# A change to a kernel

A Trainium2 kernel in Tile. Each change is traced through the code before it is run; then its result is given, and at the end why.

## The inputs

From the reference program:

~~~python
D_MODEL = 1024
BATCH = 1
SEQ = 512
DEPTH = 2
MLA_HEADS = 8
MLA_NOPE = 64
MLA_ROPE = 32
MLA_V = 64
Q_LORA = 384
KV_LORA = 256
ROPE_BASE = 10000.0
DSA_HEADS = 8
DSA_DIM = 64
IDX_HEADS = 8
IDX_DIM = 32
TOPK_MAX = 256
D_MIX = MLA_HEADS * MLA_V + DSA_HEADS * DSA_DIM
N_EXPERTS = 16
N_GROUPS = 4
EXPERTS_PER_GROUP = N_EXPERTS // N_GROUPS
TOP_K_EXPERTS = 2
GROUP_SCORE_K = 2
D_FF_EXPERT = 512
ALPHA = (2.0 * DEPTH) ** 0.25
BETA = (8.0 * DEPTH) ** -0.25
Q_BLOCK = 128
LN_EPS = 1e-5
RMS_EPS = 1e-6
SPLIT_SIZES = (Q_LORA, KV_LORA, MLA_ROPE, DSA_HEADS * DSA_DIM, DSA_DIM, DSA_DIM,
               IDX_HEADS * IDX_DIM, IDX_DIM, IDX_HEADS)
SPLIT_POINTS = tuple(int(v) for v in np.cumsum(SPLIT_SIZES)[:-1])
IN_COLS = int(sum(SPLIT_SIZES))
DSA_V_START = int(sum(SPLIT_SIZES[:5]))
kernel_name = 'hybrid_mla_dsa_grouped_moe_deepnorm'
_drawn_inputs = setup_inputs
def setup_inputs(seed: int = 0) -> dict:
    key = jax.random.key(seed)
    ks = jax.random.split(key, 20)
    f32 = jnp.float32
    nrm = lambda k, shape, s: jax.random.normal(k, shape, f32) * s
    col_scale = np.ones((IN_COLS,), np.float32)
    col_scale[DSA_V_START:DSA_V_START + DSA_DIM] = BETA
    w_in = nrm(ks[1], (DEPTH, D_MODEL, IN_COLS), D_MODEL ** -0.5) * jnp.asarray(col_scale)
    return {
        'x': jax.random.normal(ks[0], (BATCH, SEQ, D_MODEL), f32),
        'w_in': w_in,
        'q_norm_g': 1.0 + nrm(ks[2], (DEPTH, Q_LORA), 0.02),
        'w_q_up': nrm(ks[3], (DEPTH, Q_LORA, MLA_HEADS * (MLA_NOPE + MLA_ROPE)), Q_LORA ** -0.5),
        'kv_norm_g': 1.0 + nrm(ks[4], (DEPTH, KV_LORA), 0.02),
        'w_uk': nrm(ks[5], (DEPTH, KV_LORA, MLA_HEADS * MLA_NOPE), KV_LORA ** -0.5),
        'w_uv': nrm(ks[6], (DEPTH, KV_LORA, MLA_HEADS * MLA_V), BETA * KV_LORA ** -0.5),
        'w_o': nrm(ks[7], (DEPTH, D_MIX, D_MODEL), BETA * D_MIX ** -0.5),
        'ln1_g': 1.0 + nrm(ks[8], (DEPTH, D_MODEL), 0.02),
        'ln1_b': nrm(ks[9], (DEPTH, D_MODEL), 0.02),
        'router_w': nrm(ks[10], (D_MODEL, N_EXPERTS), D_MODEL ** -0.5),
        'router_bias': nrm(ks[11], (N_EXPERTS,), 0.01),
        'w_gate': nrm(ks[12], (DEPTH, N_EXPERTS, D_MODEL, D_FF_EXPERT), BETA * D_MODEL ** -0.5),
        'w_up': nrm(ks[13], (DEPTH, N_EXPERTS, D_MODEL, D_FF_EXPERT), BETA * D_MODEL ** -0.5),
        'w_down': nrm(ks[14], (DEPTH, N_EXPERTS, D_FF_EXPERT, D_MODEL), BETA * D_FF_EXPERT ** -0.5),
        'ln2_g': 1.0 + nrm(ks[15], (DEPTH, D_MODEL), 0.02),
        'ln2_b': nrm(ks[16], (DEPTH, D_MODEL), 0.02),
    }
def setup_inputs(seed=0):
    import zlib
    import numpy as np
    out = dict(_drawn_inputs(seed))
    spreads = {}
    factors = {'q_norm_g': 8.0, 'kv_norm_g': 8.0, 'router_bias': 3.895}
    for name, (base, spread) in spreads.items():
        noise = np.random.default_rng([zlib.crc32(name.encode()), seed]).standard_normal(out[name].shape)
        drawn = base * np.exp(spread * noise) if base else spread * noise
        out[name] = __import__('jax').numpy.asarray(drawn.astype(out[name].dtype))
    for name, factor in factors.items():
        out[name] = (out[name] * factor).astype(out[name].dtype)
    return out
~~~

## The kernel

This version passes the check below.

~~~python
import numpy as np
from contextlib import ExitStack
import concourse.bass as bass
import concourse.tile as tile
from concourse import mybir
from concourse._compat import with_exitstack
F32 = mybir.dt.float32
BF = mybir.dt.bfloat16
F16 = mybir.dt.float16
F32R = mybir.dt.float32r
I32 = mybir.dt.int32
AF = mybir.ActivationFunctionType
OP = mybir.AluOpType
AX = mybir.AxisListType
L, T, D = 2, 512, 1024
NT = T // 128
NE, FF = 16, 512
ALPHA = (2.0 * L) ** 0.25
CAP = 128
BIG = 1e30
NU4, NU5, NXG, NBIG, NHL = 10, 2, 2, 6, 4
POOL_EVERY = 4
LOWER = 1500
SC_MLA = 96.0 ** -0.5
SC_IDX = 32.0 ** -0.5
SC_IW = 8.0 ** -0.5
T_S, T_IQ, T_DKV, T_KVA, T_QA, T_DQ = 0, 1, 3, 4, 6, 9
N_COLT = 13
_C = {}
_off = 0
for _n, _w in (("id", 128), ("cte", 512), ("cto", 512), ("cm", 512), ("dist", 512),
               ("d0", 128), ("rik", 128), ("rkr", 128), ("rdk", 128), ("ones", 128),
               ("lt", 16), ("gw", 16), ("slot", 128), ("tok2", 4), ("slope", 8)):
    _C[_n] = (_off, _w)
    _off += _w
NCONST = _off
def make_rows():
    t = np.arange(128)[:, None] + 128 * np.arange(NT)[None, :] - 512
    return np.stack([t, 2 * t], axis=1)[..., None].repeat(NE, -1).reshape(128, 2 * NT * NE)
def make_consts():
    c = np.zeros((128, NCONST), np.float32)
    def put(name, a):
        o, w = _C[name]
        c[:, o:o + w] = a
    p = np.arange(128)[:, None]
    j = np.arange(128)[None, :]
    half = 16
    inv = (np.float32(10000.0) ** (-np.arange(half, dtype=np.float32) / np.float32(half))).astype(np.float32)
    ang = (np.arange(T, dtype=np.float32)[None, :] * inv[:, None]).astype(np.float32)
    cos = np.cos(ang).astype(np.float32)
    sin = np.sin(ang).astype(np.float32)
    cos2 = np.concatenate([cos, cos])
    sin2 = np.concatenate([-sin, sin])
    one = np.ones((64, T), np.float32)
    put("id", np.eye(128))
    put("cte", np.concatenate([one, cos2, sin2]))
    put("cto", np.concatenate([cos2, sin2, one]))
    base = p - (np.arange(512)[None, :] - 384)
    put("cm", np.where(base >= 0, 0.0, BIG))
    put("dist", base)
    put("d0", np.where(p >= j, p - j, 1e33))
    put("rik", p == (j % 32))
    put("rkr", (p == 64 + j % 32) | (p == 96 + j % 32))
    put("rdk", p == (j % 64))
    put("ones", 1.0)
    lt = (np.arange(4)[None, :] < np.arange(4)[:, None]).astype(np.float32)
    put("lt", np.broadcast_to(lt.reshape(1, 16), (128, 16)))
    put("gw", np.broadcast_to(np.tile(4.0 - np.arange(4), 4)[None], (128, 16)))
    put("slot", np.broadcast_to(np.arange(128)[None, :] + 1.0, (128, 128)))
    put("tok2", 2 * (p + 128 * np.arange(4)[None, :]))
    put("slope", np.broadcast_to(2.0 ** -(np.arange(8) + 1.0), (128, 8)))
    return c
@with_exitstack
def block_kernel(ctx, tc, xT0, x0, win, wqk, wuv, wo, gvec, lnp, rw, rb, wgu, wdn, consts, stripd, rowsd, out):
    nc = tc.nc
    PS = bass.MemoryType.PSUM
    cst = ctx.enter_context(tc.tile_pool(name="cst", bufs=1))
    big = ctx.enter_context(tc.tile_pool(name="big", bufs=NBIG))
    hlp = ctx.enter_context(tc.tile_pool(name="hlp", bufs=NHL))
    sl = ctx.enter_context(tc.tile_pool(name="sl", bufs=1))
    sm = ctx.enter_context(tc.tile_pool(name="sm", bufs=2))
    psp = ctx.enter_context(tc.tile_pool(name="psp", bufs=1, space=PS))
    drm = ctx.enter_context(tc.tile_pool(name="drm", bufs=1, space=bass.MemoryType.DRAM))
    cn = cst.tile([128, NCONST], F32, name="cn")
    strip = cst.tile([128, 512], BF, name="strip")
    gv = cst.tile([128, L, 21], F32, name="gv")
    rwt = cst.tile([128, 8, NE], F32, name="rwt")
    rbt = cst.tile([128, NE], F32, name="rbt")
    rv = cst.tile([128, 2, NT * NE], F16, name="rv")
    def C(name, a=0, b=None):
        o, w = _C[name]
        return cn[:, o + a:o + (w if b is None else b)]
    ident = C("id")
    def load_consts():
        nc.sync.dma_start(gv, gvec)
        nc.sync.dma_start(cn, consts)
        nc.sync.dma_start(strip, stripd)
        nc.sync.dma_start(rwt, rw)
        nc.sync.dma_start(rv.rearrange("p c m -> p (c m)"), rowsd)
        nc.sync.dma_start(rbt, bass.AP(tensor=rb.tensor, offset=rb.offset, ap=[[0, 128], [1, NE]]))
    XG = [cst.tile([128, D], F32, name=f"xg{i}") for i in range(NXG)]
    for t in XG:
        nc.gpsimd.memset(t, 0.0)
    def u4(name, dt=F32):
        return sl.tile([128, 1024], dt, name=name, tag="u4", bufs=NU4)
    def u4p(name, dt=F32):
        t = u4(name, dt)
        return t[:, :512], t[:, 512:]
    def u5(name):
        return sl.tile([128, 1280], F32, name=name, tag="u5", bufs=NU5)
    def ps(tag):
        return psp.tile([128, 512], F32, name=tag, bufs={"mm": 4, "tr": 2, "pv": 2}[tag])
    def bigt(dt=F32):
        return big.tile([128, 4096], dt, name="big")
    nlo = [0]
    def lo_part(lo, src, hi, sbuf):
        nlo[0] += 1
        e = nc.gpsimd if sbuf and nlo[0] % POOL_EVERY == 0 else nc.vector
        e.tensor_sub(lo, src, hi.bitcast(F32))
    def split(hi, lo, src, sbuf=False):
        nc.scalar.copy(hi, src)
        lo_part(lo, src, hi, sbuf)
    def granule(raw, g):
        t = hlp.tile([128, 2, 1024], F32R, name="hl")
        split(t[:, 0], t[:, 1], raw[:, g * 1024:(g + 1) * 1024], True)
        return t[:, 0], t[:, 1]
    def rsqrt(v, n, tag):
        h = sm.tile([128, n], I32, name=tag + "h")
        nc.vector.tensor_scalar(h, v.bitcast(I32), 1, None, op0=OP.logical_shift_right)
        z = sm.tile([128, n], F32, name=tag + "y")
        nc.vector.tensor_scalar(z.bitcast(I32), h, -1.0, float(0x5f3759df), op0=OP.mult, op1=OP.add)
        for it in range(3):
            a = sm.tile([128, n], F32, name=tag + "a")
            if n == 1:
                nc.vector.scalar_tensor_tensor(a, z, v, z, op0=OP.mult, op1=OP.mult)
            else:
                nc.vector.tensor_mul(a, z, z)
                nc.vector.tensor_mul(a, a, v)
            z2 = sm.tile([128, n], F32, name=tag + "y")
            if it < 2:
                nc.vector.scalar_tensor_tensor(z2, a, (3.0, 12.0)[it], z, op0=OP.subtract, op1=OP.mult)
            else:
                nc.vector.tensor_scalar(a, a, -1.0 / 8192, 3.0 / 32, op0=OP.mult, op1=OP.add)
                nc.vector.tensor_mul(z2, z, a)
            z = z2
        return z
    def layer_norm(z, s0, s1, g, b, out):
        nm = sm.tile([128, 1], F32, name="lnm")
        nc.vector.tensor_scalar(nm, s0, s1, -1.0 / D, op0=OP.add, op1=OP.mult)
        q = sm.tile([128, 1], F32, name="lnq")
        jk = u4("jk")
        nc.scalar.activation(jk, z, AF.Square, bias=nm, accum_out=q)
        nc.vector.scalar_tensor_tensor(out, z, nm, g, op0=OP.add, op1=OP.mult)
        v = sm.tile([128, 1], F32, name="lnv")
        nc.vector.tensor_scalar(v, q, 1.0 / D, 1e-5, op0=OP.mult, op1=OP.add)
        r = rsqrt(v, 1, "ln")
        nc.vector.scalar_tensor_tensor(out, out, r, b, op0=OP.mult, op1=OP.add)
        return nm, r
    def transpose4(src, c0):
        p = ps("tr")
        for k in range(4):
            nc.tensor.transpose(p[:, k * 128:(k + 1) * 128], src[:, c0 + k * 128:c0 + (k + 1) * 128], ident)
        return p
    def ln_params(l, i):
        r = []
        for k in (2 * i, 2 * i + 1):
            t = u4("lnp")
            a = lnp[l, k]
            nc.sync.dma_start(t, bass.AP(tensor=a.tensor, offset=a.offset, ap=[[0, 128], [1, D]]))
            r.append(t)
        return r
    xdr = [drm.tile([T, D], F32, name=f"xdr{l}") for l in range(L)]
    ydr = [drm.tile([2 * T, D], F32, name=f"ydr{l}") for l in range(L)]
    x1d = drm.tile([T, D], F32, name="x1d")
    def mm3(p, wh, wl, xh, xl, first, last):
        n = len(wh)
        for k in range(n):
            nc.tensor.matmul(p, wh[k], xh[k], start=(first and k == 0), stop=False)
            nc.tensor.matmul(p, wh[k], xl[k], start=False, stop=False)
        for k in range(n):
            nc.tensor.matmul(p, wl[k], xh[k], start=False, stop=(last and k == n - 1))
    def load_win(l, s, wraw):
        w = bigt()
        n = min(4, N_COLT - 4 * s) * 1024
        nc.sync.dma_start(w[:, :n], win[l, :, 4 * s * 1024:4 * s * 1024 + n])
        wraw[s] = w
    def attention(l, xh, xl, wraw, x_dram):
        xh = xh.rearrange("p (k t) -> p k t", k=8)
        xl = xl.rearrange("p (k t) -> p k t", k=8)
        def raw(s):
            if s not in wraw:
                load_win(l, s, wraw)
            return wraw[s]
        def proj(ct):
            th, tl = granule(raw(ct // 4), ct % 4)
            if ct + 2 < N_COLT:
                raw((ct + 2) // 4)
            wh = [th[:, k * 128:(k + 1) * 128] for k in range(8)]
            wl = [tl[:, k * 128:(k + 1) * 128] for k in range(8)]
            p = ps("mm")
            mm3(p, wh, wl, [xh[:, k, :] for k in range(8)], [xl[:, k, :] for k in range(8)], True, True)
            return p
        ke, ko = u4p("ke")
        p = proj(T_S)
        S, SR = u4p("S")
        nc.scalar.copy(S, p)
        nc.vector.tensor_mul(SR[64:128], p[64:128], C("cte")[64:128])
        iq = u4p("iq")
        for i in range(2):
            p = proj(T_IQ + i)
            nc.scalar.copy(iq[i], p)
        p = proj(T_DKV)
        dkv, sq2 = u4p("dkv")
        nc.scalar.copy(dkv, p)
        ik4, dk2 = u4p("kk")
        p = ps("mm")
        nc.tensor.matmul(p, C("rik"), S, start=True, stop=True)
        nc.scalar.copy(ik4, p)
        p = ps("mm")
        nc.tensor.matmul(p, C("rkr")[64:128], SR[64:128], start=True, stop=True)
        nc.scalar.copy(ke[64:128], p[64:128])
        nc.scalar.copy(ko[0:64], p[0:64])
        p = ps("mm")
        nc.tensor.matmul(p, C("rdk"), dkv, start=True, stop=True)
        nc.scalar.copy(dk2, p)
        dvt = sm.tile([128, NT, 64], F32, name="dvt", bufs=1)
        iwt = sm.tile([128, NT, 8], F32, name="iwt", bufs=1)
        p = transpose4(dkv, 0)
        nc.scalar.copy(dvt, p.rearrange("p (a b) -> p a b", a=NT)[:, :, 64:128])
        p = transpose4(S, 0)
        nc.scalar.activation(iwt, p.rearrange("p (a b) -> p a b", a=NT)[:, :, 32:40], AF.Copy, scale=SC_IW)
        DDt = u4("dd")
        DD3 = sm.tile([128, 128], F32, name="dd3", bufs=1)
        DD = [[C("d0")], [DDt[:, 0:256]], [DDt[:, 256:640]], [DDt[:, 640:1024], DD3]]
        for i in range(1, NT):
            n = 128 * (i + 1)
            acc, work = u4p("aw")
            rel = None
            for h in range(8):
                p = ps("mm")
                b = 32 * (h % 4)
                nc.tensor.matmul(p[:, :n], iq[h // 4][b:b + 32, i * 128:(i + 1) * 128], ik4[b:b + 32, :n],
                                 start=True, stop=True)
                if h % 2 == 0:
                    rel = u4p("rel")
                r = rel[h % 2]
                nc.scalar.activation(r[:, :n], p[:, :n], AF.Relu, scale=SC_IDX)
                w = iwt[:, i, h:h + 1]
                if h == 0:
                    nc.vector.scalar_tensor_tensor(acc[:, :n], r[:, :n], w, C("cm", 384 - 128 * i),
                                                   op0=OP.mult, op1=OP.subtract)
                else:
                    nc.vector.scalar_tensor_tensor(acc[:, :n], r[:, :n], w, acc[:, :n],
                                                   op0=OP.mult, op1=OP.add)
            keep = tc.cur_priority
            tc.cur_priority = keep + LOWER
            src = acc
            for _ in range(16):
                m8 = sm.tile([128, 8], F32, name="m8")
                nc.vector.max(m8, src[:, :n])
                nc.vector.match_replace(work[:, :n], m8, src[:, :n], -3e38)
                src = work
            nc.vector.tensor_tensor(work[:, :n], work[:, :n], acc[:, :n], op=OP.is_equal)
            o = 0
            for dd in DD[i]:
                w = dd.shape[1]
                nc.vector.scalar_tensor_tensor(dd, work[:, o:o + w], 1e33,
                                               C("dist", 384 - 128 * i + o, 384 - 128 * i + o + w),
                                               op0=OP.mult, op1=OP.add)
                o += w
            tc.cur_priority = keep
        kvg = u4p("kvg")
        sqk = u4p("sqk")
        for i in range(2):
            p = proj(T_KVA + i)
            nc.scalar.activation(kvg[i], p, AF.Copy, scale=gv[:, l, 3 + i:4 + i])
            nc.scalar.activation(sqk[i], p, AF.Square)
        nc.gpsimd.tensor_add(sqk[0], sqk[0], sqk[1])
        qg01 = u4p("qg01")
        qg2, dgt = u4p("qg2")
        qg = [qg01[0], qg01[1], qg2]
        sqq = list(u4p("sqq")) + [sq2]
        for i in range(3):
            p = proj(T_QA + i)
            nc.scalar.activation(qg[i], p, AF.Copy, scale=gv[:, l, i:i + 1])
            nc.scalar.activation(sqq[i], p, AF.Square)
            if i:
                nc.gpsimd.tensor_add(sqq[0], sqq[0], sqq[i])
        p = ps("pv")
        for j, q in enumerate((sqk[0], sqq[0])):
            for t in range(NT):
                nc.tensor.matmul(p[:, j * 4 + t:j * 4 + t + 1], q[:, t * 128:(t + 1) * 128], C("ones", 0, 1),
                                 start=True, stop=True)
        ms = sm.tile([128, 8], F32, name="ms")
        nc.vector.tensor_scalar(ms[:, 0:4], p[:, 0:4], 1.0 / 256, 1e-6, op0=OP.mult, op1=OP.add)
        nc.vector.tensor_scalar(ms[:, 4:8], p[:, 4:8], 1.0 / 384, 1e-6, op0=OP.mult, op1=OP.add)
        rs = rsqrt(ms, 8, "rms")
        bc = []
        for j, f in ((0, 1.0), (1, -SC_MLA)):
            p = ps("pv")
            for t in range(NT):
                dg = dgt[:, t * 128:(t + 1) * 128]
                nc.vector.tensor_scalar(dg, ident, rs[:, j * 4 + t:j * 4 + t + 1], f, op0=OP.mult, op1=OP.mult)
                nc.tensor.matmul(p[:, t * 128:(t + 1) * 128], C("ones"), dg, start=True, stop=True)
            bc.append(p)
        ckv = kvg
        for i in range(2):
            nc.vector.tensor_mul(ckv[i], kvg[i], bc[0])
        cte, cto = u4p("ct")
        nc.vector.tensor_mul(cte, C("cte"), bc[1])
        nc.vector.tensor_mul(cto, C("cto"), bc[1])
        wq = bigt()
        nc.sync.dma_start(wq, wqk[l])
        wqu = wq[:, :3072].rearrange("p (h k m) -> p h k m", h=8, k=3)
        wuk = wq[:, 3072:].rearrange("p (k m) -> p k m", k=2)
        wv = u4("wv").rearrange("p (k m) -> p k m", k=2)
        nc.sync.dma_start(wv, wuv[l])
        dqV = bigt().rearrange("p (a b) -> p a b", a=8)
        for i in range(4):
            p = proj(T_DQ + i)
            nc.scalar.activation(dqV[:, i, :], p, AF.Copy, scale=-0.125)
        for t in range(NT):
            p = ps("mm")
            for k in range(2):
                nc.tensor.matmul(p, ckv[k][:, t * 128:(t + 1) * 128], wv[:, k, :], start=(k == 0), stop=(k == 1))
            nc.scalar.copy(dqV[:, 4 + t, :], p)
        ch, cl = bigt(F32R), bigt(F32R)
        ptb = bigt()
        npt = [0]
        PTO = [0, 512, 896, 1152]
        PO = [0, 128, 384, 768]
        def softmax_T(score, mask):
            o = (npt[0] % 3) * 1280
            npt[0] += 1
            pt = ptb[:, o:o + 1280]
            mn = sm.tile([128, NT], F32, name="mn")
            su = sm.tile([128, NT], F32, name="su")
            P = u5("P")
            for i in range(NT):
                n = 128 * (i + 1)
                p = ps("mm")
                score(p[:, :n], i, n)
                e = P[:, PO[i]:PO[i] + n]
                nc.vector.tensor_tensor_reduce(out=e, in0=p[:, :n], in1=mask(i, n), scale=1.0, scalar=3e38,
                                               op0=OP.add, op1=OP.min, accum_out=mn[:, i:i + 1])
                nc.scalar.activation(e, e, AF.Exp, bias=mn[:, i:i + 1], scale=-1.0, accum_out=su[:, i:i + 1])
            rc = sm.tile([128, NT], F32, name="rc")
            nc.vector.reciprocal(rc, su)
            for i in range(NT):
                n = 128 * (i + 1)
                e = P[:, PO[i]:PO[i] + n]
                nc.vector.tensor_scalar(e, e, rc[:, i:i + 1], None, op0=OP.mult)
            for kb in range(NT):
                p = ps("tr")
                for i in range(kb, NT):
                    nc.tensor.transpose(p[:, (i - kb) * 128:(i - kb + 1) * 128],
                                        P[:, PO[i] + kb * 128:PO[i] + (kb + 1) * 128], ident)
                w = 512 - 128 * kb
                nc.scalar.copy(pt[:, PTO[kb]:PTO[kb] + w], p[:, :w])
            return pt
        def pv(pts, val, j):
            p = ps("pv")
            for kb in range(NT):
                for s in range(2):
                    nc.tensor.matmul(p[s * 64:(s + 1) * 64, kb * 128:], val(s, kb),
                                     pts[s][:, PTO[kb]:PTO[kb] + 512 - 128 * kb],
                                     start=(kb == 0), stop=(kb == NT - 1), skip_group_check=True)
            split(ch[:, j * 512:(j + 1) * 512], cl[:, j * 512:(j + 1) * 512], p)
        for hp in range(4):
            p = ps("mm")
            for k in range(2):
                nc.tensor.matmul(p, wuk[:, k, hp * 128:(hp + 1) * 128], ckv[k], start=(k == 0), stop=(k == 1))
            nc.scalar.copy(ke[0:64], p[0:64])
            nc.scalar.copy(ko[64:128], p[64:128])
            pts = []
            q2 = u4p("q")
            for s in range(2):
                h = 2 * hp + s
                p = ps("mm")
                for k in range(3):
                    nc.tensor.matmul(p, wqu[:, h, k, :], qg[k], start=(k == 0), stop=(k == 2))
                q = q2[s]
                nc.vector.tensor_mul(q, p, cto if s else cte)
                kk = ko if s else ke
                def score(o, i, n):
                    nc.tensor.matmul(o, q[:, i * 128:(i + 1) * 128], kk[:, :n], start=True, stop=True)
                pts.append(softmax_T(score, lambda i, n: C("cm", 384 - 128 * i)))
            pv(pts, lambda s, kb: dqV[:, 4 + kb, (2 * hp + s) * 64:(2 * hp + s + 1) * 64], hp)
        for hp in range(4):
            pts = []
            for s in range(2):
                h = 2 * hp + s
                b = 64 * s
                def score(o, i, n):
                    nc.tensor.matmul(o, dqV[b:b + 64, hp, i * 128:(i + 1) * 128], dk2[b:b + 64, :n],
                                     start=True, stop=True)
                mt = {}
                def mask(i, n):
                    if i % 2 == 0:
                        mt[0] = u4("mh")
                    o = 0 if i % 2 == 0 else 128 * i
                    m = mt[0][:, o:o + n]
                    c = 0
                    for dd in DD[i]:
                        w = dd.shape[1]
                        nc.gpsimd.tensor_tensor(m[:, c:c + w], dd, C("slope", h, h + 1).to_broadcast([128, w]),
                                                op=OP.mult)
                        c += w
                    return m
                pts.append(softmax_T(score, mask))
            pv(pts, lambda s, kb: dvt[:, kb, :], 4 + hp)
        ch = ch.rearrange("p (k t) -> p k t", k=8)
        cl = cl.rearrange("p (k t) -> p k t", k=8)
        wos = []
        for i in range(2):
            w = bigt()
            nc.sync.dma_start(w, wo[l, i])
            if i == 0:
                wos += [granule(w, j) for j in range(4)]
            else:
                for a in range(2):
                    t = bigt(F32R)
                    for b in range(2):
                        th, tl = (t[:, (2 * b + c) * 1024:(2 * b + c + 1) * 1024] for c in range(2))
                        split(th, tl, w[:, (2 * a + b) * 1024:(2 * a + b + 1) * 1024], True)
                        wos.append((th, tl))
        g, b = ln_params(l, 0)
        wgb = sm.tile([128, 8, 2, NE], F32, name="wgb", bufs=1)
        for j in range(2):
            nc.gpsimd.tensor_tensor(wgb[:, :, j, :], rwt,
                                    gv[:, l, 5 + 8 * j:13 + 8 * j][:, :, None].to_broadcast([128, 8, NE]), op=OP.mult)
        p = ps("pv")
        for k in range(8):
            nc.tensor.matmul(p[:, :2 * NE], C("ones"), wgb[:, k], start=(k == 0), stop=(k == 7))
        c01 = sm.tile([128, 2 * NE], F32, name="c01", bufs=1)
        nc.scalar.copy(c01, p[:, :2 * NE])
        pre = {("gu", 0): load_gu(l, 0)}
        R = route_tiles()
        lg = sm.tile([128, NT * NE], F32, name="lg", bufs=1)
        for t in range(NT):
            lastt = t == NT - 1
            z = u4("z")
            nc.sync.dma_start(z, x_dram[t * 128:(t + 1) * 128, :])
            ss = sm.tile([128, 2], F32, name="lns")
            pp = [ps("mm"), ps("mm")]
            for ii in ((0,), (1,)) if lastt else ((0, 1),):
                for k in range(8):
                    wh, wl = wos[k]
                    xa, xb = (x[:, k, t * 128:(t + 1) * 128] for x in (ch, cl))
                    for x, w, first, last in ((xa, wh, k == 0, False), (xa, wl, False, False), (xb, wh, False, k == 7)):
                        for i in ii:
                            nc.tensor.matmul(pp[i], x, w[:, i * 512:(i + 1) * 512], start=first, stop=last)
            if lastt:
                pre["gu", 1] = load_gu(l, 1)
            xt = u4p("xt")
            pl = ps("pv")
            for i in range(2):
                zi = z[:, i * 512:(i + 1) * 512]
                nc.vector.scalar_tensor_tensor(zi, zi, ALPHA, pp[i], op0=OP.mult, op1=OP.add,
                                               accum_out=ss[:, i:i + 1])
            x1 = u4("x1")
            nm, rs = layer_norm(z, ss[:, 0:1], ss[:, 1:2], g, b, x1)
            st = (nc.sync if t >= 2 else nc.scalar).dma_start(xdr[l][t * 128:(t + 1) * 128, :], x1)
            for i in range(2):
                nc.scalar.copy(xt[i], transpose4(z, 512 * i))
                for k in range(4 * i, 4 * i + 4):
                    nc.tensor.matmul(pl[:, :NE], xt[i][:, (k % 4) * 128:(k % 4 + 1) * 128], wgb[:, k, 0, :],
                                     start=(k == 0), stop=(k == 7))
            lt = lg[:, t * NE:(t + 1) * NE]
            nc.vector.scalar_tensor_tensor(lt, c01[:, :NE], nm, pl[:, :NE], op0=OP.mult, op1=OP.add)
            nc.vector.scalar_tensor_tensor(lt, lt, rs, c01[:, NE:], op0=OP.mult, op1=OP.add)
            if t == NT - 2:
                route(R, lg, 0, NT - 1)
        with tc.issue_after(st.ins):
            pre["wd", 0] = load_wd(l, 0)
            pre["gu", 2] = load_gu(l, 2)
        route(R, lg, NT - 1, NT)
        return R, pre
    def load_gu(l, e):
        ws = []
        for k in range(2):
            w = bigt()
            nc.sync.dma_start(w, wgu[l, e, :, 4096 * k:4096 * (k + 1)])
            ws.append(w)
        return ws
    def load_wd(l, e):
        w = bigt()
        nc.sync.dma_start(w, wdn[l, e])
        return w
    def route_tiles():
        W = NT * NE
        R = {n: sm.tile([128, W], F32, name="r_" + n, bufs=1) for n in ("pos", "a2", "gm")}
        R["sel"] = sm.tile([128, W], BF, name="r_sel", bufs=1)
        R["gates"] = sm.tile([128, 2 * NT], F32, name="r_gates", bufs=1)
        R["cmi"] = sm.tile([128, 1], I32, name="r_cmi", bufs=1)
        R["rv"] = sm.tile([128, NT * NE], F16, name="r_rv", bufs=1)
        R["scr"] = u4("route")
        R["o"] = 0
        return R
    def route(R, lg, ta, tb):
        n = tb - ta
        W = n * NE
        cs = slice(ta * NE, tb * NE)
        def st(m=W):
            t = R["scr"][:, R["o"]:R["o"] + m]
            R["o"] += m
            return t
        def tok(t):
            return t.rearrange("p (t e) -> p t e", t=n)
        def v4(t):
            return t.rearrange("p (g a b) -> p g a b", a=4, b=4)
        def v16(t):
            return t.rearrange("p (g a) -> p g a", a=16)
        G = 4 * n
        gm = R["gm"][:, cs]
        sel = R["sel"][:, cs]
        bia = st()
        nc.scalar.activation(gm, lg[:, cs], AF.Tanh, scale=0.5)
        nc.vector.tensor_scalar(gm, gm, 0.5, 0.5, op0=OP.mult, op1=OP.add)
        nc.vector.tensor_add(tok(bia), tok(gm), rbt[:, None, :].to_broadcast([128, n, NE]))
        b4 = bia.rearrange("p (g j) -> p g j", j=4)
        pr = st(G * 6).rearrange("p (g j) -> p g j", j=6)
        nc.vector.tensor_add(pr[:, :, 0:3], b4[:, :, 0:3], b4[:, :, 1:4])
        nc.vector.tensor_add(pr[:, :, 3:5], b4[:, :, 0:2], b4[:, :, 2:4])
        nc.vector.tensor_add(pr[:, :, 5:6], b4[:, :, 0:1], b4[:, :, 3:4])
        gs = st(G)
        nc.vector.reduce_max(gs, pr, axis=AX.X)
        gs4 = gs.rearrange("p (t g) -> p t g", t=n)
        mx = st(n)
        nc.vector.reduce_max(mx, gs4, axis=AX.X)
        ge = st(G)
        ge4 = ge.rearrange("p (t g) -> p t g", t=n)
        nc.vector.tensor_tensor(ge4, gs4, mx[:, :, None].to_broadcast([128, n, 4]), op=OP.is_equal)
        nc.vector.tensor_mul(ge, ge, C("gw", 0, G))
        nc.vector.reduce_max(mx, ge4, axis=AX.X)
        nc.vector.tensor_tensor(ge4, ge4, mx[:, :, None].to_broadcast([128, n, 4]), op=OP.is_equal)
        t1, t2 = st(4 * W), st(4 * W)
        lt = C("lt")[:, None, :].to_broadcast([128, G, 16])
        bj = b4[:, :, :, None].to_broadcast([128, G, 4, 4])
        bi = b4[:, :, None, :].to_broadcast([128, G, 4, 4])
        nc.vector.tensor_tensor(v4(t1), bi, bj, op=OP.is_ge)
        nc.vector.tensor_tensor(v4(t2), bi, bj, op=OP.is_gt)
        nc.vector.tensor_mul(v16(t1), v16(t1), lt)
        nc.vector.tensor_max(t1, t1, t2)
        rk = st()
        nc.vector.reduce_sum(rk, t1.rearrange("p (a b) -> p a b", b=4), axis=AX.X)
        nc.vector.scalar_tensor_tensor(sel.rearrange("p (g j) -> p g j", j=4), rk.rearrange("p (g j) -> p g j", j=4),
                                       1.5, ge[:, :, None].to_broadcast([128, G, 4]), op0=OP.is_lt, op1=OP.mult)
        pc = ps("pv")
        for t in range(ta, tb):
            o = (t - ta) * NE
            for u in range(t + 1):
                nc.tensor.matmul(pc[:, o:o + NE], strip[:, 128:256] if u < t else strip[:, 0:128],
                                 R["sel"][:, u * NE:(u + 1) * NE], start=(u == 0), stop=(u == t))
        nc.vector.tensor_mul(R["pos"][:, cs], pc[:, :W], sel)
        R["t1"] = t1
    def route_rest(R):
        W = NT * NE
        sel, gm, a2 = R["sel"], R["gm"], R["a2"]
        scr = u4("route2")
        t1, ws = scr[:, :4 * W], scr[:, 4 * W:4 * W + NT]
        def tok(t):
            return t.rearrange("p (t e) -> p t e", t=NT)
        lt = C("lt")[:, None, :].to_broadcast([128, 16, 16])
        s4 = sel.rearrange("p (g j) -> p g j", j=4)
        nc.vector.tensor_tensor(t1.rearrange("p (g a b) -> p g a b", a=4, b=4),
                                s4[:, :, None, :].to_broadcast([128, 16, 4, 4]),
                                s4[:, :, :, None].to_broadcast([128, 16, 4, 4]), op=OP.mult)
        t16 = t1.rearrange("p (g a) -> p g a", a=16)
        nc.vector.tensor_mul(t16, t16, lt)
        nc.vector.reduce_sum(a2, t1.rearrange("p (a b) -> p a b", b=4), axis=AX.X)
        nc.vector.tensor_add(R["rv"], rv[:, 1], a2)
        cmx = scr[:, 4 * W + NT:4 * W + NT + 1]
        nc.vector.reduce_max(cmx, R["pos"], axis=AX.X)
        pm = ps("tr")
        nc.tensor.transpose(pm[0:1, 0:128], cmx, ident)
        cm1 = scr[:, 4 * W + NT + 1:4 * W + NT + 2]
        nc.vector.reduce_max(cm1[0:1], pm[0:1, 0:128], axis=AX.X)
        nc.vector.tensor_copy(R["cmi"][0:1], cm1[0:1])
        nc.vector.tensor_mul(gm, gm, sel)
        nc.vector.reduce_sum(ws, tok(gm), axis=AX.X)
        nc.vector.reciprocal(ws, ws)
        nc.vector.scalar_tensor_tensor(tok(gm), tok(gm), 0.5, ws[:, :, None].to_broadcast([128, NT, NE]),
                                       op0=OP.mult, op1=OP.mult)
        t2 = scr[:, 5 * W:6 * W]
        nc.vector.tensor_mul(t1[:, :W], gm, a2)
        nc.vector.reduce_sum(R["gates"][:, NT:], tok(t1[:, :W]), axis=AX.X)
        nc.vector.tensor_sub(t2, gm, t1[:, :W])
        nc.vector.reduce_sum(R["gates"][:, :NT], tok(t2), axis=AX.X)
    def silu_mul(h, pg, pu):
        nc.scalar.activation(h, pg, AF.Tanh, scale=0.5)
        nc.vector.scalar_tensor_tensor(h, h, 1.0, pg, op0=OP.add, op1=OP.mult)
        nc.vector.tensor_mul(h, h, pu)
    def ffn_plain(l, e, xg):
        def piece(w, k):
            t = u4("wp")
            nc.sync.dma_start(t, w[l, bass.ds(e, 1), :, k * 1024:(k + 1) * 1024].rearrange("o p m -> p (o m)"))
            return t
        xt = u4p("xt")
        for i in range(2):
            nc.scalar.copy(xt[i], transpose4(xg, 512 * i))
        pg, pu = ps("mm"), ps("mm")
        for k in range(8):
            lhs = xt[k // 4][:, (k % 4) * 128:(k % 4 + 1) * 128]
            w = piece(wgu, k)
            nc.tensor.matmul(pg, lhs, w[:, :FF], start=(k == 0), stop=(k == 7))
            nc.tensor.matmul(pu, lhs, w[:, FF:], start=(k == 0), stop=(k == 7))
        h, hT = u4p("h")
        silu_mul(h, pg, pu)
        nc.scalar.copy(hT, transpose4(h, 0))
        py = [ps("pv"), ps("pv")]
        for k in range(4):
            w = piece(wdn, k)
            for i in range(2):
                nc.tensor.matmul(py[i], hT[:, k * 128:(k + 1) * 128], w[:, i * 512:(i + 1) * 512],
                                 start=(k == 0), stop=(k == 3))
        for i in range(2):
            nc.scalar.copy(xg[:, i * 512:(i + 1) * 512], py[i])
    def experts(l, r, pre):
        scat = []
        st = {}
        def fetch(e):
            oh = sm.tile([128, NT, 128], F16, name="oh")
            pos = r["pos"].rearrange("p (t e) -> p t e", t=NT)[:, :, e:e + 1]
            nc.vector.tensor_tensor(oh, C("slot")[:, None, :].to_broadcast([128, NT, 128]),
                                    pos.to_broadcast([128, NT, 128]), op=OP.is_equal)
            ii = sm.tile([128, 2], I32, name="ii", bufs=4)
            xg = XG[e % NXG]
            st[e] = dict(xg=xg, ii=ii, oh=oh)
            index(e, 0)
            nc.gpsimd.indirect_dma_start(out=xg, out_offset=None, in_=xdr[l],
                                         in_offset=bass.IndirectOffsetOnAxis(ap=ii[:, 0:1], axis=0),
                                         bounds_check=T - 1, oob_is_err=False)
        def index(e, j):
            p = ps("pv")
            for t in range(NT):
                m = (r["rv"] if j else rv[:, 0])[:, t * NE + e:t * NE + e + 1]
                nc.tensor.matmul(p[:, 0:1], st[e]["oh"][:, t, :], m, start=(t == 0), stop=(t == NT - 1))
            nc.vector.tensor_scalar(st[e]["ii"][:, j:j + 1], p[:, 0:1], (512.0, 1024.0)[j], None, op0=OP.add)
        def rows_T(e, i):
            if i == 0:
                st[e]["x"] = u4("xh", F32R), u4("xl", F32R)
            xh, xl = st[e]["x"]
            p = transpose4(st[e]["xg"], 512 * i)
            split(xh[:, i * 512:(i + 1) * 512], xl[:, i * 512:(i + 1) * 512], p)
        def gate_up(e, between):
            xh, xl = st[e]["x"]
            pg, pu = ps("mm"), ps("mm")
            for k in range(8):
                if k in between:
                    between[k]()
                wh, wl = granule(pre["gu", e][k // 4], k % 4)
                a, b = xh[:, k * 128:(k + 1) * 128], xl[:, k * 128:(k + 1) * 128]
                for x, w, last in ((a, wh, False), (b, wh, False), (a, wl, k == 7)):
                    nc.tensor.matmul(pg, x, w[:, :512], start=(k == 0 and x is a and w is wh), stop=last)
                    nc.tensor.matmul(pu, x, w[:, 512:], start=(k == 0 and x is a and w is wh), stop=last)
            h = u4("h")[:, :512]
            silu_mul(h, pg, pu)
            st[e]["h"] = h
        def h_T(e):
            p = transpose4(st[e]["h"], 0)
            hh, hl = u4p("hT", F32R)
            split(hh, hl, p)
            st[e]["hT"] = (hh, hl)
        def down(e):
            hh, hl = st[e]["hT"]
            py = [ps("pv"), ps("pv")]
            for k in range(4):
                wh, wl = granule(pre["wd", e], k)
                a, b = hh[:, k * 128:(k + 1) * 128], hl[:, k * 128:(k + 1) * 128]
                for x, w, last in ((a, wh, False), (b, wh, False), (a, wl, k == 3)):
                    for i in range(2):
                        nc.tensor.matmul(py[i], x, w[:, i * 512:(i + 1) * 512],
                                         start=(k == 0 and x is a and w is wh), stop=last)
            y = u4("y")
            for i in range(2):
                nc.scalar.copy(y[:, i * 512:(i + 1) * 512], py[i])
            s = nc.gpsimd.indirect_dma_start(out=ydr[l], in_=y, in_offset=None,
                                             out_offset=bass.IndirectOffsetOnAxis(ap=st[e]["ii"][:, 1:2], axis=0),
                                             bounds_check=2 * T - 1, oob_is_err=False)
            for o in scat:
                tc.declare_no_dep(s.ins, o.ins, reason="rows of other tokens")
            scat.append(s)
        fetch(0)
        fetch(1)
        route_rest(r)
        index(0, 1)
        index(1, 1)
        overflow(l, r)
        rows_T(0, 0)
        rows_T(0, 1)
        for e in range(NE):
            between = {}
            if e:
                between[2] = lambda: h_T(e - 1)
            if e + 1 < NE:
                between[5] = lambda: rows_T(e + 1, 0)
                between[6] = lambda: rows_T(e + 1, 1)
            if e + 2 < NE:
                between[7] = lambda: (fetch(e + 2), index(e + 2, 1))
            gate_up(e, between)
            if e:
                down(e - 1)
            if e + 1 < NE and ("wd", e + 1) not in pre:
                pre["wd", e + 1] = load_wd(l, e + 1)
            if e + 3 < NE:
                pre["gu", e + 3] = load_gu(l, e + 3)
        gb = ln_params(l, 1)
        wraw = {}
        if l + 1 < L:
            for i in range(2):
                load_win(l + 1, i, wraw)
        h_T(NE - 1)
        down(NE - 1)
        return gb, wraw
    def overflow(l, r):
        cnt = nc.values_load(r["cmi"][0:1, 0:1], min_val=0, max_val=T,
                             skip_runtime_bounds_check_because="a count of at most T tokens")
        od = drm.tile([NE, 128, NT], F32, name=f"od{l}")
        with tc.If(cnt > CAP):
            W = NT * NE
            scr = u4("oscr")
            ov, de = scr[:, :W], scr[:, W:2 * W]
            om = scr[:, 2 * W:3 * W].rearrange("p (e m) -> p e m", e=NE)
            nc.vector.tensor_scalar(ov, r["pos"], float(CAP) + 0.5, None, op0=OP.is_gt)
            d3 = de.rearrange("p (t e) -> p t e", t=NT)
            nc.vector.tensor_add(d3, r["a2"].rearrange("p (t e) -> p t e", t=NT),
                                 C("tok2")[:, :, None].to_broadcast([128, NT, NE]))
            nc.vector.tensor_scalar(de, de, -4096.0, None, op0=OP.add)
            nc.vector.tensor_mul(de, de, ov)
            nc.vector.tensor_scalar(de, de, 4096.0, None, op0=OP.add)
            nc.vector.tensor_copy(om, de.rearrange("p (t e) -> p e t", t=NT))
            nc.sync.dma_start(od.rearrange("e p m -> p e m"), om)
            with tc.For_i(0, NE, 1) as e:
                oe = sm.tile([128, NT], F32, name="o_oe", bufs=1)
                nc.sync.dma_start(oe, od[bass.ds(e, 1)].rearrange("o p m -> p (o m)"))
                oi = sm.tile([128, NT], I32, name="o_oi", bufs=1)
                nc.vector.tensor_copy(oi, oe)
                for t in range(NT):
                    xr = u4("xr")
                    nc.sync.dma_start(xr, xdr[l][t * 128:(t + 1) * 128, :])
                    ffn_plain(l, e, xr)
                    nc.gpsimd.indirect_dma_start(out=ydr[l],
                                                 out_offset=bass.IndirectOffsetOnAxis(ap=oi[:, t:t + 1], axis=0),
                                                 in_=xr, in_offset=None, bounds_check=2 * T - 1, oob_is_err=False)
    def combine(l, r, g, b):
        last = l == L - 1
        xh, xl = (None, None) if last else (bigt(F32R), bigt(F32R))
        ga = r["gates"]
        ys, xs = [], []
        for t in range(NT):
            xr = u4("xr")
            nc.sync.dma_start(xr, xdr[l][t * 128:(t + 1) * 128, :])
            xs.append(xr)
        for t in range(NT):
            if t % 2 == 0:
                yt = bigt()
            y = yt[:, (t % 2) * 2048:(t % 2 + 1) * 2048]
            nc.sync.dma_start(y, ydr[l][2 * t * 128:2 * (t + 1) * 128, :].rearrange("(p a) d -> p (a d)", a=2))
            ys.append(y)
        for t in range(NT):
            z, y0, y1 = xs[t], ys[t][:, :D], ys[t][:, D:]
            g0, g1 = ga[:, t:t + 1], ga[:, NT + t:NT + t + 1]
            nc.scalar.mul(z, z, ALPHA)
            if t == 0:
                nc.vector.scalar_tensor_tensor(z, y0, g0, z, op0=OP.mult, op1=OP.add)
            else:
                nc.scalar.activation(y0, y0, AF.Copy, scale=g0)
                nc.gpsimd.tensor_add(z, z, y0)
            ss = sm.tile([128, 1], F32, name="cs")
            nc.vector.scalar_tensor_tensor(z, y1, g1, z, op0=OP.mult, op1=OP.add, accum_out=ss)
            layer_norm(z, ss, 0.0, g, b, z)
            if last:
                nc.scalar.dma_start(out[t * 128:(t + 1) * 128, :], z)
            else:
                nc.scalar.dma_start(x1d[t * 128:(t + 1) * 128, :], z)
                for i in range(2):
                    p = transpose4(z, 512 * i).rearrange("p (a b) -> p a b", a=4)
                    c = (slice(None), slice(4 * i, 4 * i + 4), slice(t * 128, (t + 1) * 128))
                    split(xh.rearrange("p (k t) -> p k t", k=8)[c], xl.rearrange("p (k t) -> p k t", k=8)[c], p)
        return xh, xl
    xf, xh, xl = bigt(), bigt(F32R), bigt(F32R)
    w0 = bigt()
    for i in range(4):
        c = slice(i * 1024, (i + 1) * 1024)
        nc.sync.dma_start(xf[:, c], xT0[:, c])
        nc.sync.dma_start(w0[:, c], win[0, :, c])
        split(xh[:, c], xl[:, c], xf[:, c], True)
    load_consts()
    src = x0
    wraw = {0: w0}
    for l in range(L):
        r, pre = attention(l, xh, xl, wraw, src)
        (g, b), wraw = experts(l, r, pre)
        xh, xl = combine(l, r, g, b)
        src = x1d
def layouts(a):
    c = np.ascontiguousarray
    x = a["x"].reshape(T, D)
    w = a["w_in"]
    qa, kva, kr, dq, dk, dv, iq, ik, iw = np.split(w, np.cumsum([384, 256, 32, 512, 64, 64, 256, 32]), axis=2)
    sw = np.concatenate([kr[:, :, 16:], kr[:, :, :16]], axis=2)
    pad = np.zeros((L, D, 24), w.dtype)
    cols = np.concatenate([ik, iw, pad, kr, sw, iq, dk, dv, kva, qa, dq], axis=2)
    win = c(cols.reshape(L, 8, 128, N_COLT, 128).transpose(0, 2, 3, 1, 4)).reshape(L, 128, N_COLT * 1024)
    q = a["w_q_up"].reshape(L, 384, 8, 96)
    heads = []
    for h in range(8):
        nope, rope = q[:, :, h, :64], q[:, :, h, 64:]
        swap = np.concatenate([rope[..., 16:], rope[..., :16]], axis=2)
        heads.append(np.concatenate([rope, swap, nope] if h % 2 else [nope, rope, swap], axis=2))
    wqu = np.stack(heads, axis=2).reshape(L, 3, 128, 8, 128).transpose(0, 2, 3, 1, 4).reshape(L, 128, 3072)
    wuk = a["w_uk"].reshape(L, 2, 128, 512).transpose(0, 2, 1, 3).reshape(L, 128, 1024)
    gv = np.concatenate([a["q_norm_g"].reshape(L, 3, 128), a["kv_norm_g"].reshape(L, 2, 128),
                         a["ln1_g"].reshape(L, 8, 128), a["ln1_b"].reshape(L, 8, 128)], axis=1)
    lnp = np.stack([a["ln1_g"], a["ln1_b"], a["ln2_g"], a["ln2_b"]], axis=1)
    gu = np.concatenate([a["w_gate"].reshape(L, NE, 8, 128, FF), a["w_up"].reshape(L, NE, 8, 128, FF)], axis=4)
    return {
        "xT0": c(x.T.reshape(8, 128, T).transpose(1, 0, 2)).reshape(128, 8 * T),
        "x0": c(x),
        "win": win,
        "wqk": c(np.concatenate([wqu, wuk], axis=2)),
        "wuv": c(a["w_uv"].reshape(L, 2, 128, 512).transpose(0, 2, 1, 3)),
        "wo": c(a["w_o"].reshape(L, 2, 4, 128, D).transpose(0, 1, 3, 2, 4)).reshape(L, 2, 128, 4096),
        "gvec": c(gv.transpose(2, 0, 1)),
        "lnp": c(lnp),
        "rw": c(a["router_w"].reshape(8, 128, NE).transpose(1, 0, 2)),
        "rb": c(a["router_bias"].reshape(1, NE)),
        "wgu": c(gu.transpose(0, 1, 3, 2, 4)).reshape(L, NE, 128, 8 * 1024),
        "wdn": c(a["w_down"].reshape(L, NE, 4, 128, D).transpose(0, 1, 3, 2, 4)).reshape(L, NE, 128, 4096),
        "consts": make_consts(),
        "stripd": (np.arange(512)[None, :] >= np.arange(128)[:, None]).astype(mybir.dt.np(BF)),
        "rowsd": make_rows().astype(mybir.dt.np(F16)),
    }
def kernel(**inputs):
    import concourse.bacc as bacc
    from concourse.bass_utils import run_bass_kernel_spmd
    nc = bacc.Bacc("TRN2", target_bir_lowering=False, num_devices=1)
    arrays = layouts({k: np.asarray(v) for k, v in inputs.items()})
    args = [nc.dram_tensor(n, v.shape, mybir.dt.from_np(v.dtype), kind="ExternalInput").ap()
            for n, v in arrays.items()]
    args.append(nc.dram_tensor("out_0_dram", (1, T, D), F32, kind="ExternalOutput").ap()
                .rearrange("b t d -> (b t) d"))
    with tile.TileContext(nc) as tc:
        block_kernel(tc, *args)
    r = run_bass_kernel_spmd(nc, [arrays], core_ids=[0])
    return r.results[0]["out_0_dram"]
~~~

## The check

Each version is built for the chip and then run in the instruction-level simulator with its race detector on. The run must end, and the outputs must be finite and agree with the reference within bounds. A version can fail by a data race, a semaphore race, a deadlock, NaN or inf, wrong values, a read of memory that it has not written, or a refusal by the build. The simulator fills memory that was never written with NaN and refuses most reads of bytes that still belong to an earlier tile. Tile gives a tile its slot at its first write; tiles of one tag take their slots in the order in which the code first writes them, while other ready work may be reordered; a deadlock over slots is found when the kernel is built.

## Change 1, to the kernel above

~~~diff
--- before.py
+++ after.py
@@ -18,7 +18,7 @@
 ALPHA = (2.0 * L) ** 0.25
 CAP = 128
 BIG = 1e30
-NU4, NU5, NXG, NBIG, NHL = 10, 2, 2, 6, 4
+NU4, NU5, NBIG, NHL = 12, 2, 6, 4
 POOL_EVERY = 4
 LOWER = 1500
 SC_MLA = 96.0 ** -0.5
@@ -98,9 +98,6 @@
         nc.sync.dma_start(rwt, rw)
         nc.sync.dma_start(rv.rearrange("p c m -> p (c m)"), rowsd)
         nc.sync.dma_start(rbt, bass.AP(tensor=rb.tensor, offset=rb.offset, ap=[[0, 128], [1, NE]]))
-    XG = [cst.tile([128, D], F32, name=f"xg{i}") for i in range(NXG)]
-    for t in XG:
-        nc.gpsimd.memset(t, 0.0)
     def u4(name, dt=F32):
         return sl.tile([128, 1024], dt, name=name, tag="u4", bufs=NU4)
     def u4p(name, dt=F32):
@@ -452,6 +449,8 @@
                             nc.tensor.matmul(pp[i], x, w[:, i * 512:(i + 1) * 512], start=first, stop=last)
             if lastt:
                 pre["gu", 1] = load_gu(l, 1)
+                pre["xg", 0] = xg_tile()
+                pre["xg", 1] = xg_tile()
             xt = u4p("xt")
             pl = ps("pv")
             for i in range(2):
@@ -476,6 +475,10 @@
             pre["gu", 2] = load_gu(l, 2)
         route(R, lg, NT - 1, NT)
         return R, pre
+    def xg_tile():
+        t = u4("xg")
+        nc.gpsimd.memset(t, 0.0)
+        return t
     def load_gu(l, e):
         ws = []
         for k in range(2):
@@ -625,7 +628,7 @@
             nc.vector.tensor_tensor(oh, C("slot")[:, None, :].to_broadcast([128, NT, 128]),
                                     pos.to_broadcast([128, NT, 128]), op=OP.is_equal)
             ii = sm.tile([128, 2], I32, name="ii", bufs=4)
-            xg = XG[e % NXG]
+            xg = pre["xg", e] if ("xg", e) in pre else xg_tile()
             st[e] = dict(xg=xg, ii=ii, oh=oh)
             index(e, 0)
             nc.gpsimd.indirect_dma_start(out=xg, out_offset=None, in_=xdr[l],
~~~

### Trace

1. Hunks in order.
   - The constants line drops `NXG` and sets `NU4` from 10 to 12; `NU5, NBIG, NHL` stay 2, 6, 4.
   - The `XG` list and its one-time memsets leave pool `cst`.
   - Attention, last t: two `xg_tile()` calls, stored in `pre["xg", 0]` and `pre["xg", 1]`.
   - New `xg_tile`: a [128, 1024] F32 tile of tag u4 with a GpSimd memset.
   - `fetch` takes the tile from `pre` or makes one.

2. Names. `NU4, NU5, NBIG, NHL = 12, 2, 6, 4` unpacks four values. The printed uses of `NXG` were the list and `e % NXG`, both gone. `xg_tile` is defined in `block_kernel` before the layer loop calls attention. `pre = {("gu", 0): load_gu(l, 0)}` runs before the t loop and is fresh per layer, so layer 1 cannot receive a layer 0 tile.

3. Space. Removed: 2 × 4096 = 8192 bytes per partition. Added: slots 11 and 12 of u4, 2 × 4096 = 8192 bytes. The growth is zero.

4. Is every gathered row defined? An expert with c < 128 tokens has empty slots. For those, `oh` is all zero, so `index(e, 0)` gives 0 + 512, beyond `bounds_check=T - 1` = 511, and with `oob_is_err=False` the row is skipped. Its bytes must come from elsewhere. A recycled u4 slot would hold an earlier tile, but `nc.gpsimd.memset(t, 0.0)` covers all 1024 columns of 128 partitions. Expert 0 and 1 use the tiles cleared in attention; expert 2, 9 or 15 finds no key in `pre` and clears its own. Empty rows are zeros, and their scatter index 1024 is dropped by `2 * T - 1`.

5. Are memset and gather ordered? Both come from GpSimd, but queue order alone would not suffice: the Trainium skill's GPSIMD page says the eight cores do not wait for each other, and a DMA's data moves on separate engines. Here both write the same tile object, so Tile records a write-after-write and emits the wait. The later `transpose4(st[e]["xg"], ...)` is a read of that tile after the DMA. The memset is an SBUF write, legal on GpSimd.

6. Can the u4 slots deadlock in attention? The new first writes come at t = 3, after the z load. Live there: two `lnp`, `route` (first written at t = 2), z, and now xg0 and xg1: 6. Next in code come `xt`, `jk` and `x1`: 9 of 12. `DDt`, `dk2`, `ke`, `q`, `mh` have no use left after the head loops. Earlier in attention no xg exists, and two slots more are available than in the passing version.

7. Experts, first trip. `fetch(0)` and `fetch(1)` reuse xg0 and xg1. `route_rest` adds `route2`: about 3, with `route` perhaps draining. Inside `tc.If`, `oscr`, `xr`, `xt`, `wp`, `h` add at most 5, with several `wp` optional overlap; the two xg held across the block leave 10 slots for it. `rows_T(0, ...)` writes xh, xl and ends xg0.

8. Does `gate_up(0)` hold a cycle? k = 5, 6 write xh1, xl1 and read xg1 for the last time; k = 7 makes xg2. Live: x0 (2), x1 (2), xg2, then h0: 6. The readers of xg0 and xg1 precede the new memset in code, and a count of 6 leaves slots free, so its slot does not depend on anything after it.

9. Middle trip e = 7. k = 2: x7 (2), xg8, h6, hT6: 5. k = 6: x8 adds 2, h6 done, xg8 ending. k = 7: xg9. Then h7: x7, x8, hT6, xg9, h7 = 7. `down(6)` adds y: 8 at most, with x7 already finished. Below 12.

10. Last trips. e = 13 makes xg15; e = 14 reads it at k = 5, 6; e = 15 makes none, since `e + 2 < NE` fails. Tail: two `lnp`, h15, hT15, y: 5. Combine holds 4 `xr`, `lnp`, `jk`: 7.

11. Does ordered first writing break this argument? The earliest unfinished instruction in code order needs a slot; the holders of its tag were first written earlier, and those still live are exactly the ones counted above. Reordering of other work cannot raise the number. `tc.issue_after(st.ins)` covers only the `wd` and `gu` loads, which are queued behind a store that precedes them.

12. Late binding: `lambda: (fetch(e + 2), index(e + 2, 1))` is called inside the same trip, so `e` is right. `ii` and `oh` lifetimes are unaltered.

13. Weighing. No fault was found. The riskiest new access is the gather into a recycled slot, where skipped rows would expose old bytes; `nc.gpsimd.memset(t, 0.0)` in `xg_tile` closes it, and the slot count peaks well under 12 wherever xg is live. The forecast is a pass.

Verdict before the run: it passes the check (chance of passing: 93 in 100).

### Result

The version deadlocked.

~~~text
DeadlockException: Deadlock detected!
Tile hl_2795 (needed by I-2796, InstTensorCopy from kernel.py::118) is waiting for a slot of tag 'hl' (without tag= or offset=, a tile's tag is its name) of pool 'hlp' (bufs=4); all of that tag's slots are held by hl_2759, hl_2768, hl_2777, hl_2786.
Tile oh_3138 (needed by I-3139, InstTensorTensor from kernel.py::628) is waiting for a slot of tag 'oh' (without tag= or offset=, a tile's tag is its name) of pool 'sm' (bufs=2); all of that tag's slots are held by oh_2838, oh_2966.
Tile oscr_2389 (needed by I-2388, BassTileConditionalBlock from kernel.py::723) is waiting for a slot of tag 'u4' of pool 'sl' (bufs=12); only 2 of that tag's slots are held (by xg_2238, xg_2240), but this control-flow block can't start until as many are free as its body uses.
Tile big_2871 (needed by I-2872, InstDMACopy from kernel.py::491) is waiting for a slot of tag 'big' (without tag= or offset=, a tile's tag is its name) of pool 'big' (bufs=6); all of that tag's slots are held by big_1823, big_2234, big_2236, big_2296, big_2298, big_2300.
If the tiles on a line above must be live at the same time, raise bufs= for their tag or give some of them another tag.
  line 847, in kernel: with tile.TileContext(nc) as tc:
~~~

## Trying a fix

The third line of the message is decisive: `oscr_2389`, first tile of the `tc.If` body, waits on tag u4 although only `xg_2238` and `xg_2240` hold slots of 12, so 10 are free. The body makes 1 `oscr` plus, for each of 4 t, `xr`, `xt`, 12 `wp` and `h`: 61 tiles. Its need is thus likely capped at all 12 slots. Both xg, made in attention, are read by `rows_T` only after `overflow(l, r)`, and the transposes that read them first write `tr` tiles, a tag that the body also uses, earlier in the code, so neither side can move. The `hl`, `oh` and `big` lines are likely later work stuck behind it. Step 7 counted simultaneous tiles instead. The change put xg into u4. No u4 tile may live across the block, so both early tiles must go and both fetches follow it. Raising `NU4` would likely raise the need too.

~~~diff
--- before.py
+++ after.py
@@ -450,6 +450,4 @@
             if lastt:
                 pre["gu", 1] = load_gu(l, 1)
-                pre["xg", 0] = xg_tile()
-                pre["xg", 1] = xg_tile()
             xt = u4p("xt")
             pl = ps("pv")
@@ -629,5 +627,5 @@
                                     pos.to_broadcast([128, NT, 128]), op=OP.is_equal)
             ii = sm.tile([128, 2], I32, name="ii", bufs=4)
-            xg = pre["xg", e] if ("xg", e) in pre else xg_tile()
+            xg = xg_tile()
             st[e] = dict(xg=xg, ii=ii, oh=oh)
             index(e, 0)
@@ -685,10 +683,10 @@
                 tc.declare_no_dep(s.ins, o.ins, reason="rows of other tokens")
             scat.append(s)
+        route_rest(r)
+        overflow(l, r)
         fetch(0)
         fetch(1)
-        route_rest(r)
         index(0, 1)
         index(1, 1)
-        overflow(l, r)
         rows_T(0, 0)
         rows_T(0, 1)
~~~

With `route` and `route2` finished, no u4 tile is live when the block starts, so all 12 slots can be free. Both xg tiles then get their first writes after `oscr` and end in `rows_T`. The order of `route_rest` before `index(e, 1)` is kept, and space is unchanged. The remaining risk is a slot cycle in the expert loop, where the count peaks near 8 of 12, or a fault hidden so far. A pass is likely. Chance of passing: 91 in 100.

The patched version passed the check.

The run confirms that the build orders the block and that the outputs pass; the patched version was not run on a chip. It cures the fault but gives up clearing xg in attention and gathering for experts 0 and 1 ahead of `route_rest` and the block. "Both early tiles must go" is too strong: a tag that the body leaves alone, such as u5, would free u4 as well. How the need is counted stays unproven.

## Why change 1 failed

The deciding rule comes from the message: a control-flow block starts only when as many slots of a tag are free as its body uses. Tile schedules an `If` as one discrete unit, so a tile written before it cannot give its slot back in time if its last reader has to follow the block; here the transposes of `rows_T` that read both xg first write `tr` tiles, and the body's `tr` tiles come earlier in the code. The passing kernel was protected because `XG` lay in pool `cst`, so no gather buffer took a slot of the body's tag.

On a chip. The build stops while the instructions are being ordered, so no program exists and nothing reaches a chip.

The trace in hindsight. Step 7 reached the place and closed it wrongly. It was right that "the two xg held across the block leave 10 slots for it", but it set against them a need of "at most 5". It assumed that a control-flow block takes slots tile by tile, as straight code does. Moving tiles that live across the block into the tag its body cycles through was the visible danger.

Step 11 rests on the same error: the message shows the two holders that step 7 counted, but the argument looks at holders alone, and the block's demand was never counted. Step 13's "peaks well under 12" falls with it. Steps 8 and 9 count straight code, and the expert trips they describe got their slots in the patched version. The full memset and the gather into the same tile, of steps 4 and 5, are kept there, though experts 0 and 1 now clear their tiles in `fetch`, and it passed with them.

To carry over. When a change moves a tile into a tag that a `tc.If` body also uses, check whether the tile is written before the block, not used in its body, and read after it. If so, subtract it from `bufs` and compare the rest with what the whole body uses of that tag, not with its minimum live set. That use is likely capped at `bufs`, since the passing kernel's body makes 61 u4 tiles on 10 slots; if so, no tile of the tag that the body does not itself use may live across a body that makes at least `bufs` of them.
